# A change to a kernel

A Trainium2 kernel in Tile. Each change is traced through the code before it is run; then its result is given, and at the end why.

## The inputs

From the reference program:

~~~python
D_MODEL = 1024
BATCH = 1
SEQ = 256
DEPTH = 2
HEAD_DIM = 64
ROPE_THETA = 10000.0
RET_HEADS = 4
RET_DK = 64
RET_DV = 64
RET_CHUNK = 128
SWA_Q_HEADS = 6
SWA_KV_HEADS = 2
SWA_WINDOW = 128
SWA_BLOCK = 128
MLA_HEADS = 6
MLA_Q_RANK = 384
MLA_KV_RANK = 256
MLA_NOPE = 64
MLA_ROPE = 32
MLA_V = 64
MLA_BLOCK = 128
RET_W = RET_HEADS * RET_DV
SWA_W = SWA_Q_HEADS * HEAD_DIM
MLA_W = MLA_HEADS * MLA_V
D_MIX = RET_W + SWA_W + MLA_W
IN_SIZES = (
    RET_HEADS * RET_DK,
    RET_HEADS * RET_DK,
    RET_W,
    RET_W,
    SWA_Q_HEADS * HEAD_DIM,
    SWA_KV_HEADS * HEAD_DIM,
    SWA_KV_HEADS * HEAD_DIM,
    MLA_Q_RANK,
    MLA_KV_RANK,
    MLA_ROPE,
)
IN_COLS = sum(IN_SIZES)
N_EXPERTS = 16
N_GROUPS = 4
EXPERTS_PER_GROUP = N_EXPERTS // N_GROUPS
TOP_K = 2
D_EXPERT = 256
DEEPNORM_ALPHA = (2 * DEPTH) ** 0.25
DEEPNORM_BETA = (8 * DEPTH) ** -0.25
LN_EPS = 1e-5
RMS_EPS = 1e-6
NEG_INF = -1e30
N_HEADS = 8
N_KV_HEADS = 2
GQA_GROUP = N_HEADS // N_KV_HEADS
def setup_inputs(seed=0):
    out = dict(first_inputs(seed))
    for name, value in second_inputs(seed + 1).items():
        if name != "x":
            out[name + "_2"] = value
    return out
def setup_inputs(seed=0):
    import zlib
    import numpy as np
    out = dict(_drawn_inputs(seed))
    spreads = {}
    factors = {'ret_gn_w': 8.0,
     'swa_sinks': 8.0,
     'mla_q_norm_w': 5.607,
     'mla_kv_norm_w': 5.541,
     'b_gate_2': 8.0,
     'attn_sink_2': 23.925}
    for name, (base, spread) in spreads.items():
        noise = np.random.default_rng([zlib.crc32(name.encode()), seed]).standard_normal(out[name].shape)
        drawn = base * np.exp(spread * noise) if base else spread * noise
        out[name] = __import__('jax').numpy.asarray(drawn.astype(out[name].dtype))
    for name, factor in factors.items():
        out[name] = (out[name] * factor).astype(out[name].dtype)
    return out
~~~

## The kernel

This version passes the check below. Parts that the changes do not touch are left out, as marked.

~~~python
import math
from collections import namedtuple
from contextlib import ExitStack
import numpy as np
import concourse.bass as bass
import concourse.tile as tile
from concourse import mybir
from concourse._compat import with_exitstack
F32 = mybir.dt.float32
F32R = mybir.dt.float32r
BF16 = mybir.dt.bfloat16
I32 = mybir.dt.int32
AF = mybir.ActivationFunctionType
ALU = mybir.AluOpType
PSUM = bass.MemoryType.PSUM
P = 128
T = 256
D = 1024
KT = 8
NL = 2
NE = 16
DFF = 2816
NF = DFF // P
ALPHA = float((2 * NL) ** 0.25)
LN_EPS = 1e-5
RMS_EPS = 1e-6
NEG = -1e30
RAW = 2048
PIECE = 1024
GATES_AHEAD = 4
TAIL = 3
WARM = (24, 12, 60, 20)
LAG = 2
AFFINE_AT = (5, 7, 9, 11)
SCORES_AHEAD = 1
POOL_STEPS = ((0, 1, 2, 3, 4, 5, 19, 21, 27, 29, 31), (0, 2, 4, 5, 6, 7), (0, 1, 2, 3, 4, 5), (0, 1, 2, 3, 4, 5), (0, 1, 2, 3, 4, 5))
PHASE = {"cq": 0, "gu": 1, "f1w1": 2, "qk2": 3, "f2w1": 4}
SWA_PERM = [0, 3, 1, 4, 2, 5]
GQA_PERM = [0, 4, 1, 5, 2, 6, 3, 7]
ROT_ORDER = [*range(8), *range(16, 40), *range(8, 16), *range(40, 64)]
OUT_ORDER = [5, 6, 7, 0, 1, 2, 3, 4]
def recipe():
    segs = []
    def wide(name, l, kts, n):
        for kt in kts:
            segs.append((name, l, kt * P, 0, n))
    def blocks(name, l, nkt, bs):
        for b in bs:
            for kt in range(nkt):
                segs.append((name, l, kt * P, b * P, P))
    for l in range(NL):
        if l == 0:
            for kt in range(0, 8, 2):
                wide("cq", l, range(kt, kt + 2), 384)
                segs.append(None)
        else:
            wide("cq", l, range(8), 384)
        wide("ckv", l, range(8), 288)
# ... lines 59 to 65 left out
        wide("wo", l, OUT_ORDER, D)
        segs.append(None)
        for e in range(NE):
            wide("gu", l * NE + e, range(8), 512)
            wide("dn", l * NE + e, range(2), D)
            segs.append(None)
    def ffn(i, l):
        for f in range(NF):
            blocks(f"f{i}w1", l, 8, [f])
            blocks(f"f{i}w3", l, 8, [f])
            wide(f"f{i}w2", l, [f], D)
# ... lines 77 to 80 left out
        for kt in range(8):
# ... lines 82 to 96 left out
    tiles = []
    cur, piece, width = [], [], 0
    def close_piece():
        nonlocal piece
        if piece:
            cur.append(piece)
            piece = []
    def close_tile():
        nonlocal cur, width
        close_piece()
        if cur:
            tiles.append(cur)
        cur, width = [], 0
# ... lines 110 to 169 left out
    tiles, total = layout()
# ... lines 171 to 179 left out
COLS = {}
# ... lines 181 to 188 left out
NCOLS = _n
REPS = {}
# ... lines 191 to 197 left out
NREPS = _n
ROWS = ["ln1_g", "ln1_b", "ln2_g", "ln2_b"]
# ... lines 200 to 219 left out
def constants():
# ... lines 221 to 234 left out
    def tables(period, half, inv):
        cs = np.ones((P, T), f)
        sn = np.zeros((P, T), f)
        ang = (pos[:, None] * inv[None, :]).astype(f)
        for m in range(P):
            d = m % period % half
            if d < len(inv):
                cs[m] = np.cos(ang[:, d])
                sn[m] = np.sin(ang[:, d]) * (-1.0 if m % period < half else 1.0)
        return [cs, sn]
# ... lines 245 to 262 left out
    c["cb1"] = np.concatenate(
        [kpe] + tables(64, 32, inv64) + [np.tile(g(ang32).T, (8, 1)) for g in (np.cos, np.sin)]
        + [zero, tri, upper, tri, dec.reshape(P, 4 * 384)],
        axis=1,
# ... lines 267 to 278 left out
        axis=1,
# ... lines 280 to 282 left out
class Weights:
    def __init__(self, nc, raw, pieces, flat):
        self.nc, self.raw, self.pieces, self.flat = nc, raw, pieces, flat
        self.tiles = layout()[0]
        self.loaded = []
        self.phase, self.step = 0, 0
        self.segs = self._run()
    def fill(self):
        off, w, t = self.tiles.pop(0)
        r = self.raw.tile([P, RAW], F32, name="raw", tag="raw")
        self.nc.sync.dma_start(out=r[:, :w], in_=self.flat[off : off + w * P].rearrange("(p c) -> p c", p=P))
        self.loaded.append((r, t))
    def _run(self):
        nc = self.nc
        while self.tiles or self.loaded:
# ... lines 298 to 301 left out
            for p in t:
# ... lines 303 to 308 left out
                hi = self.pieces.tile([P, PIECE], F32R, name="whi", tag="whi")
                lo = self.pieces.tile([P, PIECE], F32R, name="wlo", tag="wlo")
# ... lines 311 to 322 left out
    def pool_steps(self):
        return () if self.phase is None else POOL_STEPS[self.phase]
    def next(self, name):
        s, hi, lo = next(self.segs)
        assert s[0] == name, (s, name)
        return hi, lo
@with_exitstack
def build(ctx: ExitStack, tc: tile.TileContext, ap, tap=None, parts=("b1", "b2")):
    nc = tc.nc
    V, S, G, TE = nc.vector, nc.scalar, nc.gpsimd, nc.tensor
    tap = tap or (lambda name, t: None)
    cst = ctx.enter_context(tc.tile_pool(name="cst", bufs=1))
    rawp = ctx.enter_context(tc.tile_pool(name="rawp", bufs=6))
    piecep = ctx.enter_context(tc.tile_pool(name="piecep", bufs=5))
    t16 = ctx.enter_context(tc.tile_pool(name="t16", bufs=2))
    tok = ctx.enter_context(tc.tile_pool(name="tok", bufs=2))
    tiny = ctx.enter_context(tc.tile_pool(name="tiny", bufs=2))
    ps = ctx.enter_context(tc.tile_pool(name="ps", bufs=2, space=PSUM))
    def bank(tag, name):
        return ps.tile([P, 512], F32, name=name, tag=tag, bufs={"acc": 4, "mm": 2, "tr": 2}[tag])
    cperm = cst.tile([P, ap["cperm"].shape[1]], F32, name="cperm")
    cols = cst.tile([P, NCOLS], F32, name="cols")
    reps = cst.tile([P, NREPS], F32, name="reps")
    rw = cst.tile([P, KT, NE], F32, name="rw")
# ... lines 347 to 349 left out
    keyw = cperm[:, 924:928]
    cntw = cst.tile([P, 268], BF16, name="cntw")
    rb5 = cst.tile([P, NE], F32, name="rb5")
    zeros = cst.tile([P, 256], BF16, name="zeros")
    G.memset(zeros, 0.0)
    def col(name, l, j=None):
        o, w = COLS[name, l]
        return cols[:, o : o + w] if j is None else cols[:, o + j : o + j + 1]
    def rep(name, l):
        o, w = REPS[name, l]
        return reps[:, o : o + w]
    W = Weights(nc, rawp, piecep, ap["wflat"])
    def junk():
        return tiny.tile([P, 512], BF16, name="junk", tag="junk", bufs=1)
    def mm(out, lhsT, rhs, start, stop):
        return TE.matmul(out, lhsT=lhsT, rhs=rhs, start=start, stop=stop)
    def mm3(out, a, b, start, stop):
        mm(out, a[0], b[0], start, False)
        mm(out, a[0], b[1], False, False)
        mm(out, a[1], b[0], False, stop)
    def keep_clock(n):
        o = bank("mm", "idle")
        for _ in range(n):
            mm(o[:, :256], zeros[:, :P], zeros, True, True)
    def gemm_wide(name, x, nk, outs, order=None, nseg=1, tail=1):
        groups = [[i] for i in range(nk - tail)] + [list(range(nk - tail, nk))]
        for group in groups:
            ws = [[W.next(name) for s in range(nseg)] for i in group]
            for t in range(2):
                for i, w in zip(group, ws):
                    kt = order[i] if order else i
                    xa = tuple(h[:, kt, t * P : (t + 1) * P] for h in x[:2])
                    for s in range(nseg):
                        for o, c0, c1 in outs[t][s::nseg]:
                            mm3(o, xa, (w[s][0][:, c0:c1], w[s][1][:, c0:c1]), i == 0, i == nk - 1)
    def gemm_block(name, x, nk, out):
        for kt in range(nk):
            w = W.next(name)
            mm3(out, w, tuple(h[:, kt, :] for h in x[:2]), kt == 0, kt == nk - 1)
    def gemm_halves(name, x, nk, out):
        for kt in range(nk):
            hi, lo = W.next(name)
            mm(out, hi, x.both[:, :, kt, :], kt == 0, False)
            mm(out[:, :T], lo, x.high[:, kt, :], False, kt == nk - 1)
    def rsqrt_n(x, r, n, factor):
        i = tiny.tile([P, n], I32, name="rvi", tag="rv_i", bufs=2)
        y = tiny.tile([P, n], F32, name="rvy", tag="rv_y", bufs=2)
        a = tiny.tile([P, n], F32, name="rva", tag="rv_a", bufs=2)
        b = tiny.tile([P, n], F32, name="rvb", tag="rv_b", bufs=2)
        c1 = 0.703952253
        k = 1.0 / (c1 * c1)
        V.tensor_single_scalar(out=i, in_=x.bitcast(I32), scalar=1, op=ALU.arith_shift_right)
        V.tensor_scalar(out=y.bitcast(I32), in0=i, scalar1=-1.0, scalar2=float(0x5F1FFFF9), op0=ALU.mult, op1=ALU.add)
        V.tensor_tensor(out=a, in0=y, in1=y, op=ALU.mult)
        V.tensor_tensor(out=a, in0=a, in1=x, op=ALU.mult)
        V.scalar_tensor_tensor(out=b, in0=a, scalar=-2.38924456, in1=y, op0=ALU.add, op1=ALU.mult)
        V.tensor_tensor(out=a, in0=b, in1=b, op=ALU.mult)
        V.tensor_tensor(out=a, in0=a, in1=x, op=ALU.mult)
        V.scalar_tensor_tensor(out=y, in0=a, scalar=-k * 10.0 / 3.0, in1=a, op0=ALU.add, op1=ALU.mult)
        V.scalar_tensor_tensor(out=y, in0=y, scalar=5.0 * k * k, in1=b, op0=ALU.add, op1=ALU.mult)
        V.tensor_scalar(out=r, in0=y, scalar1=-c1 * 0.375 / (k * k) * factor, scalar2=None, op0=ALU.mult)
    def rsqrt(x, name, factor=1.0):
        i = tiny.tile([P, 1], I32, name=name + "i", tag="rs_i", bufs=4)
        y = tiny.tile([P, 1], F32, name=name + "y", tag="rs_y", bufs=4)
        a = tiny.tile([P, 1], F32, name=name + "a", tag="rs_a", bufs=4)
        y1 = tiny.tile([P, 1], F32, name=name + "y1", tag="rs_y1", bufs=4)
        r = tiny.tile([P, 1], F32, name=name + "r", tag="rs_r", bufs=8)
        V.tensor_single_scalar(out=i, in_=x.bitcast(I32), scalar=1, op=ALU.arith_shift_right)
        V.tensor_scalar(out=y.bitcast(I32), in0=i, scalar1=-1.0, scalar2=float(0x5F1FFFF9), op0=ALU.mult, op1=ALU.add)
        c1 = 0.703952253
        k = 1.0 / (c1 * c1)
        V.scalar_tensor_tensor(out=a, in0=y, scalar=x, in1=y, op0=ALU.mult, op1=ALU.mult)
        V.scalar_tensor_tensor(out=y1, in0=a, scalar=-2.38924456, in1=y, op0=ALU.add, op1=ALU.mult)
        V.scalar_tensor_tensor(out=a, in0=y1, scalar=x, in1=y1, op0=ALU.mult, op1=ALU.mult)
        V.scalar_tensor_tensor(out=y, in0=a, scalar=-k * 10.0 / 3.0, in1=a, op0=ALU.add, op1=ALU.mult)
        V.scalar_tensor_tensor(out=a, in0=y, scalar=5.0 * k * k, in1=y1, op0=ALU.add, op1=ALU.mult)
        V.tensor_scalar(out=r, in0=a, scalar1=-c1 * 0.375 / (k * k) * factor, scalar2=None, op0=ALU.mult)
        return r
    def split_evac(hi, lo, src, scale=None):
        if scale is None:
            S.copy(hi, src)
            V.tensor_tensor(out=lo, in0=src, in1=hi.bitcast(F32), op=ALU.subtract)
        else:
            S.activation(out=hi, in_=src, func=AF.Copy, scale=scale)
            V.scalar_tensor_tensor(
                out=lo, in0=src, scalar=scale, in1=hi.bitcast(F32), op0=ALU.mult, op1=ALU.subtract
            )
    def new_hl(name):
        t = t16.tile([P, 2, KT, T], F32R, name=name, tag="t16")
        return Split(t[:, 0], t[:, 1], t)
    def transpose_scaled(xn, hl, gain):
        hi, lo = hl.high, hl.low
        for k2 in range(KT // 2):
            tr = bank("tr", "trx")
            for j in range(2):
                kt = 2 * k2 + j
                for t in range(2):
                    TE.transpose(tr[:, j * T + t * P : j * T + (t + 1) * P], xn[:, t, kt * P : (kt + 1) * P], ident)
            for j in range(2):
                kt = 2 * k2 + j
                split_evac(hi[:, kt, :], lo[:, kt, :], tr[:, j * T : (j + 1) * T], gain[:, kt : kt + 1])
    def rms_T(h, gain, name, work, hl=None):
        if hl is None:
            hl = new_hl("xT_" + name)
            transpose_scaled(h, hl, gain)
        rs = [rms_scale(h, t, name) for t in range(2)]
        o = bank("tr", "rrow")
        for t in range(2):
            dg = work.tile([P, P], F32, name="dg", tag="dg", bufs=2)
            V.tensor_scalar(out=dg, in0=ident, scalar1=rs[t], scalar2=None, op0=ALU.mult)
            mm(o[:, t * P : (t + 1) * P], ones, dg, True, True)
        row = work.tile([P, T], F32, name="row", tag="row", bufs=2)
        S.copy(row, o[:, :T])
        return hl, rs, row
    def rms_scale(h, t, name):
        ss = tiny.tile([P, 2], F32, name="ss_" + name, tag="ss")
        for n in range(2):
            S.activation(out=junk(), in_=h[:, t, n * 512 : (n + 1) * 512], func=AF.Square, accum_out=ss[:, n : n + 1])
        m = tiny.tile([P, 1], F32, name="ms_" + name, tag="ms")
        V.tensor_scalar(out=m, in0=ss[:, 0:1], scalar1=ss[:, 1:2], scalar2=D * RMS_EPS, op0=ALU.add, op1=ALU.add)
        return rsqrt(m, name + str(t), D**0.5)
    def ln_stats(r, t, name):
        st = tiny.tile([P, 2, 6], F32, name="st_" + name, tag="bnst")
        mv = tiny.tile([P, 2], F32, name="mv_" + name, tag="bnmv")
        for n in range(2):
            V.bn_stats(out=st[:, n, :], in_=r[:, t, n * 512 : (n + 1) * 512])
        V.bn_aggr(out=mv, in_=st)
        ve = tiny.tile([P, 1], F32, name="ve_" + name, tag="bnve")
        V.tensor_scalar(out=ve, in0=mv[:, 1:2], scalar1=LN_EPS, scalar2=None, op0=ALU.add)
        return mv[:, 0:1], rsqrt(ve, name + str(t))
    def ln_hat(r, name):
        xh = tok.tile([P, 2, D], F32, name="xh_" + name, tag="tok")
        for t in range(2):
            mu, rs = ln_stats(r, t, name)
            nb = tiny.tile([P, 1], F32, name="nb_" + name, tag="bnnb")
            V.scalar_tensor_tensor(out=nb, in0=mu, scalar=-1.0, in1=rs, op0=ALU.mult, op1=ALU.mult)
            S.activation(out=xh[:, t, :512], in_=r[:, t, :512], func=AF.Identity, scale=rs, bias=nb)
            V.tensor_scalar(
                out=xh[:, t, 512:], in0=r[:, t, 512:], scalar1=mu, scalar2=rs, op0=ALU.subtract, op1=ALU.mult
            )
        return xh
    def affine_T(xh, hl, g, b, work):
        hi, lo = hl.high, hl.low
        for k2 in range(KT // 2):
            tr = bank("tr", "trx")
            for j in range(2):
                kt = 2 * k2 + j
                for t in range(2):
                    TE.transpose(tr[:, j * T + t * P : j * T + (t + 1) * P], xh[:, t, kt * P : (kt + 1) * P], ident)
            for j in range(2):
                kt = 2 * k2 + j
                affine_evac(hi[:, kt, :], lo[:, kt, :], tr[:, j * T : (j + 1) * T], g[:, kt : kt + 1], b[:, kt : kt + 1], work)
    def affine_evac(hi, lo, src, g, b, work):
        n = src.shape[-1]
        tmp = work.tile([P, n], F32, name="aff", tag=f"aff{n}", bufs=2)
        S.activation(out=hi, in_=src, func=AF.Identity, scale=g, bias=b)
        V.tensor_scalar(out=tmp, in0=src, scalar1=g, scalar2=b, op0=ALU.mult, op1=ALU.add)
        V.tensor_tensor(out=lo, in0=tmp, in1=hi.bitcast(F32), op=ALU.subtract)
    def softmax_head(work, sc, width, masks, scales, nsink, sink, name):
        tot = sum(width)
        pr = work.tile([P, tot], F32, name="pr_" + name, tag="pr", bufs=2)
        nm = work.tile([P, 2], F32, name="nm_" + name, tag="nm", bufs=4)
        den = work.tile([P, 2], F32, name="den_" + name, tag="den", bufs=4)
        rec = work.tile([P, 2], F32, name="rec_" + name, tag="rec", bufs=4)
        o = 0
        for t in range(2):
            c = slice(o, o + width[t])
            V.tensor_tensor_reduce(
                out=pr[:, c], in0=sc[:, c], in1=masks[t], scale=scales[t], scalar=nsink if nsink is not None else 3e38,
                op0=ALU.add, op1=ALU.min, accum_out=nm[:, t : t + 1],
            )
            S.activation(
# ... lines 522 to 524 left out
        if sink is not None:
            es = work.tile([P, 2], F32, name="es_" + name, tag="es", bufs=4)
            S.activation(out=es, in_=nm, func=AF.Exp, bias=sink, scale=1.0)
            V.tensor_tensor(out=den, in0=den, in1=es, op=ALU.add)
        V.reciprocal(out=rec, in_=den)
# ... lines 530 to 535 left out
    def copy_to(turn, out, src):
        return V.tensor_copy(out, src) if turn else S.copy(out, src)
    def swap_halves(src, dst):
        for p in range(0, P, 32):
            S.dma_start(out=dst[p : p + 32], in_=src[p ^ 32 : (p ^ 32) + 32])
    def rope(src, swapped, dst, cosT, sinT):
        shape = [P, src.shape[1], T]
        G.tensor_tensor(out=dst, in0=src, in1=cosT.unsqueeze(1).to_broadcast(shape), op=ALU.mult)
        V.tensor_tensor(out=swapped, in0=swapped, in1=sinT.unsqueeze(1).to_broadcast(shape), op=ALU.mult)
        return V.tensor_tensor(out=dst, in0=dst, in1=swapped, op=ALU.add)
    def attention1(l, x, hl, work, cb):
# ... lines 547 to 552 left out
        nsink = work.tile([P, 6], F32, name="nsink")
        V.tensor_scalar(out=nsink, in0=rep("sink1", l), scalar1=-1.0, scalar2=None, op0=ALU.mult)
        cq = work.tile([P, 2, 384], F32, name="cq", tag="cq")
        ckv = work.tile([P, 2, 288], F32, name="ckv", tag="ckv")
        kp4 = work.tile([P, 2, 128], F32, name="kp4")
        nrq = work.tile([P, 2], F32, name="nrq")
        oq = [bank("acc", f"oq{t}") for t in range(2)]
        gemm_wide("cq", hl, 8, [[(oq[t][:, :384], 0, 384)] for t in range(2)])
        ssq = work.tile([P, 2], F32, name="ssq")
# ... lines 562 to 567 left out
        sskv = work.tile([P, 2], F32, name="sskv")
        for t in range(2):
            S.activation(out=junk()[:, :256], in_=okv[t][:, :256], func=AF.Square, accum_out=sskv[:, t : t + 1])
            m = tiny.tile([P, 1], F32, name="mkv", tag="ms")
# ... lines 572 to 575 left out
        for t in range(2):
            m = tiny.tile([P, 1], F32, name="mq", tag="ms")
# ... lines 578 to 580 left out
        kr1 = work.tile([P, 2, 32], F32, name="kr1")
        kr2 = work.tile([P, 2, 32], F32, name="kr2")
        kr = ckv[:, :, 256:288]
        V.tensor_tensor(out=kr1, in0=kr, in1=kpe_t[:, :, 0, :], op=ALU.mult)
        V.tensor_tensor(out=kr2[:, :, 0:16], in0=kr[:, :, 16:32], in1=kpe_t[:, :, 1, 0:16], op=ALU.mult)
        V.tensor_tensor(out=kr2[:, :, 16:32], in0=kr[:, :, 0:16], in1=kpe_t[:, :, 1, 16:32], op=ALU.mult)
# ... lines 587 to 592 left out
        ct = work.tile([P, 2, 5, T], F32R, name="ct", tag="ct")
        cth, ctl = ct[:, 0], ct[:, 1]
        mq = work.tile([P, 6, T], F32, name="mq")
        mk = work.tile([P, 6, T], F32, name="mk")
# ... lines 597 to 607 left out
        rq8 = tok.tile([P, 8, T], F32, name="rq8", tag="tok")
# ... lines 609 to 616 left out
        vv = work.tile([P, 2, 384], F32, name="vv")
# ... lines 618 to 626 left out
        qr = work.tile([P, 2, T], F32, name="qr", tag="qr")
# ... lines 628 to 630 left out
        for b in range(2):
            t1 = work.tile([P, T], F32, name="rp1", tag="rp1", bufs=2)
# ... lines 633 to 648 left out
        mv = work.tile([P, 2, 384], F32, name="mv")
# ... lines 650 to 654 left out
        def attend(name, score, vals, masks, scales, sinks, nsinks, first):
            def scores(h):
                sc = bank("mm", "sc")
                score(h, sc)
                return sc
            sc = scores(0)
            for b in range(3):
                out = bank("tr", "po")
                for j in range(2):
# ... lines 664 to 670 left out
                    ptS = work.tile([P, 384], F32, name="ptS", tag="ptS", bufs=2)
# ... lines 672 to 676 left out
        def score(h, sc):
            mm(sc[:, 0:P], mq[:, h, :P], mk[:, h, :P], True, True)
            mm(sc[:, P : P + T], mq[:, h, P:], mk[:, h, :], True, True)
# ... lines 680 to 686 left out
        sqk = work.tile([P, 4, T], F32, name="sqk", tag="ct")
# ... lines 688 to 696 left out
        gg = work.tile([P, 2, 256], F32, name="gg", tag="cq")
        for t in range(2):
            th = work.tile([P, 256], F32, name="th", tag="rp1", bufs=2)
# ... lines 700 to 705 left out
        for h in range(4):
# ... lines 707 to 711 left out
            sT = work.tile([P, 384], F32, name="sT", tag="ptS", bufs=2)
# ... lines 713 to 718 left out
        ro = work.tile([P, 2, 256], F32, name="ro", tag="ckv")
        cen = work.tile([P, 2, 4, 64], F32, name="cen", tag="qr")
        mu = work.tile([P, 2, 4], F32, name="mu")
        va = work.tile([P, 2, 4], F32, name="va")
        rsg = work.tile([P, 2, 4], F32, name="rsg")
        for t in range(2):
            o3 = oret[t][:, :256].rearrange("p (h d) -> p h d", h=4)
            sq = work.tile([P, 4, 64], F32, name="sq", tag="pr", bufs=2)
# ... lines 727 to 731 left out
        V.tensor_scalar(out=va, in0=va, scalar1=1.0 / 64, scalar2=LN_EPS, op0=ALU.mult, op1=ALU.add)
# ... lines 733 to 742 left out
        def score(h, sc):
            r, b = slice(h % 2 * 64, h % 2 * 64 + 64), h // 2
            mm(sc[:, 0:P], sqk[r, b, :P], sqk[r, 3, :P], True, True)
            mm(sc[:, P : P + T], sqk[r, b, P:], sqk[r, 3, :], True, True)
# ... lines 747 to 755 left out
        def residual(t):
            for n in range(2):
                c = slice(n * 512, (n + 1) * 512)
                V.scalar_tensor_tensor(out=x[:, t, c], in0=x[:, t, c], scalar=ALPHA, in1=oo[t][n], op0=ALU.mult, op1=ALU.add)
            return x
        return residual, router
    def router_weights(l, work):
        gw = tiny.tile([P, KT, NE], F32, name="gw", tag="gw", bufs=1)
        bw = work.tile([P, 384], F32, name="bw", tag="pr", bufs=2)[:, :P].rearrange("p (k e) -> p k e", k=KT)
        bs = tiny.tile([P, 2, NE], F32, name="bs", tag="bs", bufs=1)
        sums = tiny.tile([P, 2, NE], F32, name="bsum", tag="bsum", bufs=1)
        G.tensor_tensor(out=gw, in0=rw, in1=col("ln1_g", l).unsqueeze(2).to_broadcast([P, KT, NE]), op=ALU.mult)
        G.tensor_tensor(out=bw, in0=rw, in1=col("ln1_b", l).unsqueeze(2).to_broadcast([P, KT, NE]), op=ALU.mult)
        V.tensor_reduce(out=bs[:, 0], in_=gw.rearrange("p k e -> p e k"), axis=mybir.AxisListType.X, op=ALU.add)
        V.tensor_reduce(out=bs[:, 1], in_=bw.rearrange("p k e -> p e k"), axis=mybir.AxisListType.X, op=ALU.add)
        o = bank("tr", "rws")
        mm(o[:, : 2 * NE], ones, bs.rearrange("p a e -> p (a e)"), True, True)
        V.tensor_scalar(out=sums[:, 0], in0=o[:, :NE], scalar1=1.0 / D, scalar2=None, op0=ALU.mult)
        V.tensor_copy(sums[:, 1], o[:, NE : 2 * NE])
        G.tensor_tensor(out=gw, in0=gw, in1=sums[:, 0:1].to_broadcast([P, KT, NE]), op=ALU.subtract)
        return gw, sums[:, 1]
    def route(rT, stats, router, work):
        gw, bs = router
        lg = bank("mm", "lg")
        lgs = work.tile([P, 2, NE], F32, name="lgs")
# ... lines 781 to 790 left out
        def w(shape, name):
            return work.tile([P] + shape, F32, name=name)
        TT, TS = V.tensor_tensor, V.tensor_scalar
        sc = w([2, 4, 4], "rsc")
        bi = w([2, 4, 4], "rbi")
        S.activation(out=sc.rearrange("p t g e -> p (t g e)"), in_=lgs.rearrange("p t e -> p (t e)"), func=AF.Tanh, scale=0.5)
# ... lines 797 to 806 left out
        V.tensor_reduce(out=gs.rearrange("p t g -> p (t g)"), in_=pr, axis=mybir.AxisListType.X, op=ALU.max)
        mx = w([2], "rmx")
        V.tensor_reduce(out=mx, in_=gs, axis=mybir.AxisListType.X, op=ALU.max)
        G1 = w([2, 4], "rG")
        Gb = work.tile([P, 2, 4], BF16, name="rGb")
# ... lines 812 to 814 left out
        V.tensor_reduce(out=mx, in_=gs, axis=mybir.AxisListType.X, op=ALU.max)
# ... lines 816 to 827 left out
        tot = w([4], "rtot")
        rk4 = w([2, 4], "rrk4")
        slot = w([2], "rslot")
        flat = lambda a: a.rearrange("p t g -> p (t g)")
        TT(out=flat(rk4), in0=flat(G1), in1=cn[:, :8], op=ALU.mult)
        V.tensor_reduce(out=slot, in_=rk4, axis=mybir.AxisListType.X, op=ALU.add)
        V.tensor_copy(tot, cn[:, 8:12])
        def gates():
            TS(out=sc, in0=sc, scalar1=0.5, scalar2=0.5, op0=ALU.mult, op1=ALU.add)
            pk = w([2, 4, 4], "rpk")
# ... lines 838 to 855 left out
            dn = w([2], "rdn")
            V.tensor_reduce(out=dn, in_=vs, axis=mybir.AxisListType.X, op=ALU.add)
            V.reciprocal(out=dn, in_=dn)
            TT(out=vs, in0=vs, in1=dn.unsqueeze(2).to_broadcast([P, 2, 4]), op=ALU.mult)
            return vs
        return G1, slot, tot, gates
    def moe(l, residual, router):
        with ExitStack() as es:
            work = es.enter_context(tc.tile_pool(name="moe", bufs=1))
            gb = work.tile([P, 2, D], F32, name="gb1")
            base = (4 * l) * D
            for j in range(2):
                nc.sync.dma_start(
                    out=gb[:, j, :], in_=ap["rows"][base + j * D : base + (j + 1) * D].partition_broadcast(P)
                )
            rT = work.tile([P, 2, KT, P], F32, name="rT", tag="m8")
            stats = []
            xs = [work.tile([P, 2, D], F32R, name=f"xs{t}", tag="hl8", bufs=2) for t in range(2)]
            def centre(t):
                mu, rs = stats[t]
                nb = tiny.tile([P, 1], F32, name="nb_ln1", tag="bnnb")
                V.scalar_tensor_tensor(out=nb, in0=mu, scalar=-1.0, in1=rs, op0=ALU.mult, op1=ALU.mult)
                for n in range(2):
                    c = slice(n * 512, (n + 1) * 512)
                    S.activation(out=r[:, t, c], in_=r[:, t, c], func=AF.Identity, scale=rs, bias=nb)
                    S.copy(xs[t][:, 0, c], r[:, t, c])
                    split = G.tensor_tensor(
                        out=xs[t][:, 1, c], in0=r[:, t, c], in1=xs[t][:, 0, c].bitcast(F32), op=ALU.subtract
                    )
                return split
            for t in range(2):
                r = residual(t)
                stats.append(ln_stats(r, t, "ln1"))
                for k4 in range(2):
                    tr = bank("acc", "trx")
                    for j in range(4):
                        kt = 4 * k4 + j
                        TE.transpose(tr[:, j * P : (j + 1) * P], r[:, t, kt * P : (kt + 1) * P], ident)
                    with tc.high_priority(offset=200):
                        S.copy(rT[:, t, 4 * k4 : 4 * k4 + 4, :].rearrange("p k s -> p (k s)"), tr)
                if t == 0:
                    centre(0)
            G1, slot, tot, late = route(rT, stats, router, work)
            split = centre(1)
            tap(f"G{l}", G1)
            pm = work.tile([P, 2, 4, P], F32R, name="pm")
            for t in range(2):
                routed = V.tensor_scalar(
                    out=pm[:, t].rearrange("p g s -> p (g s)"), in0=iota, scalar1=slot[:, t : t + 1],
                    scalar2=None, op0=ALU.is_equal,
                )
            xgh = t16.tile([P, KT, 512], F32R, name="xgh", tag="t16")
            xgl = t16.tile([P, KT, 512], F32R, name="xgl", tag="t16")
            o0 = bank("tr", "ogu")
            for kt in range(KT + LAG):
                if kt < KT:
                    c = slice(kt * P, (kt + 1) * P)
                    o = bank("mm" if kt % 3 == 2 else "acc", "og")
                    for q in range(2):
                        for t in range(2):
                            mm(o, xs[t][:, q, c], pm[:, t].rearrange("p g s -> p (g s)"), t + q == 0, t + q == 2)
                    affine_evac(
                        xgh[:, kt, :], xgl[:, kt, :], o, col("ln1_g", l, kt), col("ln1_b", l, kt), work
                    )
                if kt >= LAG:
                    i = kt - LAG
                    with tc.issue_after(split.ins):
                        w = W.next("gu")
                    mm3(o0, (xgh[:, i, :P], xgl[:, i, :P]), w, i == 0, i == KT - 1)
            gates = late()
            tap(f"gates{l}", gates)
            def gate_up(e, half=None):
                g = e // 4
                o = bank("tr", "ogu")
                for kt in range(KT):
                    c = slice(g * P, (g + 1) * P)
                    w = W.next("gu")
                    mm3(o, (xgh[:, kt, c], xgl[:, kt, c]), w, kt == 0, kt == KT - 1)
                    if kt == 3 and half:
                        half()
                return o
            mi = work.tile([P, 2], I32, name="mi")
            mf = work.tile([P, 4], F32, name="mf")
            m1 = work.tile([P, 2], F32, name="m1")
# ... lines 940 to 944 left out
            V.tensor_reduce(out=m1[:, 0:1], in_=tot, axis=mybir.AxisListType.X, op=ALU.max)
            V.tensor_scalar(out=mf, in0=tot, scalar1=128.5, scalar2=None, op0=ALU.is_gt)
            V.tensor_tensor(out=mf, in0=mf, in1=keyw, op=ALU.mult)
            V.tensor_reduce(out=m1[:, 1:2], in_=mf, axis=mybir.AxisListType.X, op=ALU.add)
            V.tensor_scalar(out=m1[:, 1:2], in0=m1[:, 1:2], scalar1=-4.0, scalar2=16.0, op0=ALU.mult, op1=ALU.add)
            V.tensor_scalar(out=m1[:, 1:2], in0=m1[:, 1:2], scalar1=12.0, scalar2=None, op0=ALU.min)
            V.tensor_copy(mi, m1)
            most = nc.values_load(mi[0:1, 0:1], min_val=0, max_val=T)
            group = nc.values_load(mi[0:1, 1:2], engines=[mybir.EngineType.SP], min_val=0, max_val=12)
            with tc.If(most > P):
                overflow(l, xs, gates, G1, slot, acc, group, work)
            gp = bank("mm", "gp")
            for g in range(4):
                for t in range(2):
                    mm(gp[:, g * 4 : (g + 1) * 4], pm[:, t, g, :].bitcast(F32), gates[:, t, :], t == 0, t == 1)
            gsl = work.tile([P, 16], F32, name="gsl")
            V.tensor_copy(gsl, gp[:, :16])
            pT = work.tile([P, 4, T], F32R, name="pT")
# ... lines 963 to 971 left out
            def down(e, hh, w):
                nonlocal ya
                g, j = e // 4, e % 4
                for f in range(2):
                    for n in range(2):
                        c = slice(n * 512, (n + 1) * 512)
                        a = tuple(x[:, f * P : (f + 1) * P] for x in hh)
                        mm3(ya[n], a, (w[f][0][:, c], w[f][1][:, c]), j == 0 and f == 0, j == 3 and f == 1)
                if j == 3:
                    y = work.tile([P, 2, D], F32R, name="ysp", tag="hl8", bufs=2)
                    for n in range(2):
                        c = slice(n * 512, (n + 1) * 512)
                        split_evac(y[:, 0, c], y[:, 1, c], ya[n])
                    for t in range(2):
                        for n in range(2):
                            c = slice(n * 512, (n + 1) * 512)
                            mm(acc[t][n], pT[:, g, t * P : (t + 1) * P], y[:, 0, c], False, False)
                            mm(acc[t][n], pT[:, g, t * P : (t + 1) * P], y[:, 1, c], False, g == 3)
            def turn(o, a):
                for f in range(2):
                    TE.transpose(o[:, f * P : (f + 1) * P], a[:, f * P : (f + 1) * P], ident)
                hh = work.tile([P, 2, 256], F32R, name="hh", tag="hh", bufs=2)
                split_evac(hh[:, 0, :], hh[:, 1, :], o[:, :256])
                return hh[:, 0, :], hh[:, 1, :]
            def finish(e, o, wd):
                sl = work.tile([P, 256], F32, name="sl", tag="sl", bufs=2)
                a = work.tile([P, 256], F32, name="a", tag="a", bufs=2)
                S.activation(out=sl, in_=o[:, :256], func=AF.Silu)
                V.scalar_tensor_tensor(
                    out=a, in0=o[:, 256:], scalar=gsl[:, e : e + 1], in1=sl, op0=ALU.mult, op1=ALU.mult
                )
                return e, (o, a), wd
            pend = finish(0, o0, [W.next("dn") for _ in range(2)])
            for e in range(1, NE + 1):
                hh = []
                if e < NE:
                    o = gate_up(e, lambda: hh.extend(turn(*pend[1])))
                    wd = [W.next("dn") for _ in range(2)]
                else:
                    hh.extend(turn(*pend[1]))
                if pend[0] % 4 == 0:
# ... lines 1013 to 1016 left out
                if e in AFFINE_AT:
                    t, j = divmod(AFFINE_AT.index(e), 2)
                    op = ALU.add if j else ALU.mult
                    with tc.issue_after(W.on_pool.ins):
                        G.tensor_tensor(out=r[:, t, :], in0=r[:, t, :], in1=gb[:, j, :], op=op)
            keep_clock(WARM[2])
            r2 = tok.tile([P, 2, D], F32, name="r2", tag="tok")
            for t in range(2):
                for n in range(2):
                    c = slice(n * 512, (n + 1) * 512)
                    V.scalar_tensor_tensor(
                        out=r2[:, t, c], in0=r[:, t, c], scalar=ALPHA, in1=acc[t][n], op0=ALU.mult, op1=ALU.add
                    )
            tap(f"r2_{l}", r2)
        return r2
    def overflow(l, xs, gates, G1, slot, acc, first, work):
        with tc.tile_pool(name="ovf", bufs=1) as ov:
            rk = ov.tile([P, 2], F32, name="rk")
            gi = ov.tile([P, 2, 4], F32, name="gi")
            for t in range(2):
                V.tensor_tensor(out=gi[:, t], in0=G1[:, t], in1=iota[:, ::P], op=ALU.mult)
            V.tensor_reduce(out=rk, in_=gi, axis=mybir.AxisListType.X, op=ALU.add)
            V.tensor_tensor(out=rk, in0=slot, in1=rk, op=ALU.subtract)
            V.tensor_scalar(out=rk, in0=rk, scalar1=-128.0, scalar2=None, op0=ALU.add)
            pm = ov.tile([P, 2, P], F32R, name="opm")
            for t in range(2):
                V.tensor_scalar(out=pm[:, t, :], in0=iota[:, :P], scalar1=rk[:, t : t + 1], scalar2=None, op0=ALU.is_equal)
            xy = work.tile([P, 2, D], F32, name="oxy", tag="m8")
            x, y = xy[:, 0].rearrange("p (k s) -> p k s", k=KT), xy[:, 1]
            for kt in range(KT):
                o = bank("mm", "oog")
                c = slice(kt * P, (kt + 1) * P)
                for t in range(2):
                    mm(o[:, :P], xs[t][:, 0, c], pm[:, t, :], t == 0, False)
                    mm(o[:, :P], xs[t][:, 1, c], pm[:, t, :], False, t == 1)
                S.activation(
                    out=x[:, kt, :], in_=o[:, :P], func=AF.Identity, scale=col("ln1_g", l, kt), bias=col("ln1_b", l, kt)
                )
            gp = bank("mm", "ogp")
            for t in range(2):
                mm(gp[:, :4], pm[:, t, :].bitcast(F32), gates[:, t, :], t == 0, t == 1)
            gs = ov.tile([P, 4], F32, name="ogs")
            V.tensor_copy(gs, gp[:, :4])
            pT = ov.tile([P, 2, P], F32, name="opT")
# ... lines 1061 to 1066 left out
            for j in range(4):
                def load(c0):
                    q0, c = P * (c0 // RAW * RAW), c0 % RAW
                    n = min(RAW, 6144 - c0 // RAW * RAW)
                    part = view[bass.ds(first + j, 1), q0 : q0 + P * n].rearrange("a (p c) -> p (a c)", p=P)
                    w = ov.tile([P, 512], F32, name="ow", tag="ow", bufs=1)
                    nc.sync.dma_start(out=w, in_=part[:, c : c + 512])
                    return w
# ... lines 1075 to 1077 left out
                sl = ov.tile([P, 256], F32, name="osl", tag="osl")
# ... lines 1079 to 1083 left out
                aT = ov.tile([P, 256], F32, name="oaT", tag="oaT")
# ... lines 1085 to 1098 left out
    def ffn(i, h, l, work, hl=None):
        hl, rs, row = rms_T(h, col(f"f{i}n", l), f"f{i}", work, hl)
        acc = [[bank("acc", f"f{t}{n}") for n in range(2)] for t in range(2)]
        pend = None
        def down(*steps):
            for t in range(2):
                for f, hh, w in steps:
                    a = tuple(x[:, t * P : (t + 1) * P] for x in hh)
                    for n in range(2):
                        c = slice(n * 512, (n + 1) * 512)
                        mm3(acc[t][n], a, (w[0][:, c], w[1][:, c]), f == 0, f == NF - 1)
        for f in range(NF):
# ... lines 1111 to 1117 left out
            sl = work.tile([P, T], F32, name="fsl", tag="rp1", bufs=2)
            hp = work.tile([P, T], F32, name="fhp", tag="w1k", bufs=2)
            vl = work.tile([P, T], F32, name="fvl", tag="rp1", bufs=2)
            hh = work.tile([P, 2, T], F32R, name="fhh", tag="w2k", bufs=2)
# ... lines 1122 to 1133 left out
        hn = tok.tile([P, 2, D], F32, name=f"h{i}", tag="tok")
        for t in range(2):
            hr = tiny.tile([P, 1], F32, name="hr", tag="hr")
# ... lines 1137 to 1141 left out
    def mixer(h, l, work, cb):
        cos16, sin16 = cb[:, 0:256], cb[:, 256:512]
        m0, m1 = cb[:, 512:768], cb[:, 768:1024]
        pool = cb[:, 1024:2112].rearrange("p (s w t) -> p s w t", s=2, w=4)
        hl, rs, row = rms_T(h, col("mixn", l), "mx", work)
        nsink = work.tile([P, 8], F32, name="nsink2")
        V.tensor_scalar(out=nsink, in0=rep("sink2", l), scalar1=-1.0, scalar2=None, op0=ALU.mult)
        hb = work.tile([P, 16], F32, name="hb")
        V.tensor_scalar(out=hb, in0=col("bgate", l), scalar1=0.5, scalar2=None, op0=ALU.mult)
        pw = work.tile([P, 4, P], F32, name="pw")
        S.dma_start(out=pw, in_=ap["poolw"][:, l])
        nsc = work.tile([P, 2], F32, name="nsc")
        for t in range(2):
            V.tensor_scalar(out=nsc[:, t : t + 1], in0=rs[t], scalar1=-0.125, scalar2=None, op0=ALU.mult)
        q = work.tile([P, 5, T], F32, name="q2", tag="pTm")
        qr = work.tile([P, 5, T], F32, name="q2r")
# ... lines 1158 to 1164 left out
        swapped = work.tile([P, 5, T], F32, name="q2s", tag="vp")
# ... lines 1166 to 1178 left out
        vp = work.tile([P, 2, 640], F32, name="vp", tag="vp")
# ... lines 1180 to 1184 left out
        aT = work.tile([P, 2, 4, T], F32R, name="aT", tag="aT")
        def scores(i):
            b, j = divmod(i, 2)
            sc = bank("acc", "sc2")
            for t in range(2):
                o, c = sc[:, t * T : (t + 1) * T], slice(t * P, (t + 1) * P)
                mm(o, qs[j][:, b, c], ks[:, j], True, False)
                mm(o, qs[j][half[j], b, c], kl[half[j]], False, True)
            return sc
        sc = [scores(i) for i in range(SCORES_AHEAD)]
        for b in range(4):
            out = bank("tr", "po2")
            for j in range(2):
# ... lines 1198 to 1209 left out
                ptS = work.tile([P, 512], F32, name="ptS2", tag="w2k", bufs=2)
# ... lines 1211 to 1215 left out
        pT = work.tile([P, 2, 4, T], F32R, name="pTm", tag="pTm")
        for g in range(4):
# ... lines 1218 to 1222 left out
            pl = work.tile([P, T], F32, name="pl", tag="w1k", bufs=2)
# ... lines 1224 to 1227 left out
        def gate(m):
            o = bank("mm", "ogt")
            gemm_block("ga", hl, 8, o[:, :T])
            gemm_block("gb", hl, 8, o[:, T:])
            gt = work.tile([P, 512], F32, name="gt", tag="gt", bufs=GATES_AHEAD)
            V.tensor_tensor(
                out=gt.rearrange("p (b t) -> p b t", b=2), in0=row.unsqueeze(1).to_broadcast([P, 2, T]),
                in1=o.rearrange("p (b t) -> p b t", b=2), op=ALU.mult,
            )
            S.activation(out=gt[:, :T], in_=gt[:, :T], func=AF.Tanh, scale=0.5, bias=hb[:, m : m + 1])
            S.activation(out=gt[:, T:], in_=gt[:, T:], func=AF.Tanh, scale=0.5, bias=hb[:, 8 + m : 9 + m])
            gts[m] = gt
        def branch(m):
            o = bank("mm", "obr")
            gemm_block("bra", (aT[:, 0], aT[:, 1]), 4, o[:, :T])
            gemm_block("brp", (pT[:, 0], pT[:, 1]), 4, o[:, T:])
            mg = work.tile([P, 512], F32, name="mg", tag="w2k", bufs=2)
            V.scalar_tensor_tensor(out=mg, in0=gts.pop(m), scalar=1.0, in1=o, op0=ALU.add, op1=ALU.mult)
            ms = work.tile([P, T], F32, name="msum", tag="w1k", bufs=2)
            G.tensor_tensor(out=ms, in0=mg[:, :T], in1=mg[:, T:], op=ALU.add)
            split_evac(ml[0][:, m, :], ml[1][:, m, :], ms, 0.5)
# ... lines 1249 to 1257 left out
        hn = tok.tile([P, 2, D], F32, name="hmx", tag="tok")
# ... lines 1259 to 1263 left out
    xT = tok.tile([P, KT, T], F32, name="x0T", tag="tok")
# ... lines 1265 to 1276 left out
    V.tensor_scalar(out=rb5, in0=rep("rbias", 0), scalar1=0.5, scalar2=None, op0=ALU.add)
    x = tok.tile([P, 2, D], F32, name="x0", tag="tok")
    for l in range(NL):
        with tc.tile_pool(name="at1", bufs=1) as work:
            cb = work.tile([P, ap["cb1"].shape[1]], F32, name="cb1")
            residual, router = attention1(l, x, hl, work, cb)
        r2 = moe(l, residual, router)
        xh = ln_hat(r2, "ln2")
        with tc.tile_pool(name="ln2w", bufs=1) as work:
            gf = work.tile([P, 2, KT], F32, name="gf")
# ... lines 1287 to 1293 left out
            gb = work.tile([P, 2, D], F32, name="gb2")
# ... lines 1295 to 1297 left out
            x = tok.tile([P, 2, D], F32, name="x2", tag="tok")
            for t in range(2):
                E = V if l + 1 == NL and t else G
# ... lines 1301 to 1304 left out
    with tc.tile_pool(name="b2", bufs=1) as work:
        cb = work.tile([P, ap["cb2"].shape[1]], F32, name="cb2")
        S.dma_start(out=cb, in_=ap["cb2"])
# ... lines 1308 to 1314 left out
        fg = work.tile([P, D], F32, name="fg", tag="aT")
        S.dma_start(out=fg, in_=ap["rows"][4 * NL * D : (4 * NL + 1) * D].partition_broadcast(P))
        y = tok.tile([P, 2, D], F32, name="y", tag="tok")
# ... lines 1318 to 1346 left out
def kernel(**inputs):
# ... lines 1348 to 1351 left out
    for name, v in host_arrays(inputs).items():
        arrays[f"in_{name}_dram"] = v
        ap[name] = nc.dram_tensor(f"in_{name}_dram", v.shape, mybir.dt.from_np(v.dtype), kind="ExternalInput").ap()
    ap["out"] = nc.dram_tensor("out_0_dram", (T, D), F32, kind="ExternalOutput").ap()
# ... lines 1356 to 1360 left out
~~~

## The check

Each version is built for the chip and then run in the instruction-level simulator with its race detector on. The run must end, and the outputs must be finite and agree with the reference within bounds. A version can fail by a data race, a semaphore race, a deadlock, NaN or inf, wrong values, a read of memory that it has not written, or a refusal by the build. The simulator fills memory that was never written with NaN and refuses most reads of bytes that still belong to an earlier tile. Tile gives a tile its slot at its first write; tiles of one tag take their slots in the order in which the code first writes them, while other ready work may be reordered; a deadlock over slots is found when the kernel is built.

## Change 1, to the kernel above

~~~diff
--- before.py
+++ after.py
@@ -31,7 +31,8 @@
 TAIL = 3
 WARM = (24, 12, 60, 20)
 LAG = 2
-AFFINE_AT = (5, 7, 9, 11)
+SEED_AT = 4
+AFFINE_AT = (1, 1, 2, 3)
 SCORES_AHEAD = 1
 POOL_STEPS = ((0, 1, 2, 3, 4, 5, 19, 21, 27, 29, 31), (0, 2, 4, 5, 6, 7), (0, 1, 2, 3, 4, 5), (0, 1, 2, 3, 4, 5), (0, 1, 2, 3, 4, 5))
 PHASE = {"cq": 0, "gu": 1, "f1w1": 2, "qk2": 3, "f2w1": 4}
@@ -468,24 +469,24 @@
         m = tiny.tile([P, 1], F32, name="ms_" + name, tag="ms")
         V.tensor_scalar(out=m, in0=ss[:, 0:1], scalar1=ss[:, 1:2], scalar2=D * RMS_EPS, op0=ALU.add, op1=ALU.add)
         return rsqrt(m, name + str(t), D**0.5)
-    def ln_stats(r, t, name):
+    def ln_stats(r, name):
         st = tiny.tile([P, 2, 6], F32, name="st_" + name, tag="bnst")
         mv = tiny.tile([P, 2], F32, name="mv_" + name, tag="bnmv")
         for n in range(2):
-            V.bn_stats(out=st[:, n, :], in_=r[:, t, n * 512 : (n + 1) * 512])
+            V.bn_stats(out=st[:, n, :], in_=r[n])
         V.bn_aggr(out=mv, in_=st)
         ve = tiny.tile([P, 1], F32, name="ve_" + name, tag="bnve")
         V.tensor_scalar(out=ve, in0=mv[:, 1:2], scalar1=LN_EPS, scalar2=None, op0=ALU.add)
-        return mv[:, 0:1], rsqrt(ve, name + str(t))
+        return mv[:, 0:1], rsqrt(ve, name)
     def ln_hat(r, name):
         xh = tok.tile([P, 2, D], F32, name="xh_" + name, tag="tok")
         for t in range(2):
-            mu, rs = ln_stats(r, t, name)
+            mu, rs = ln_stats(r[t], name + str(t))
             nb = tiny.tile([P, 1], F32, name="nb_" + name, tag="bnnb")
             V.scalar_tensor_tensor(out=nb, in0=mu, scalar=-1.0, in1=rs, op0=ALU.mult, op1=ALU.mult)
-            S.activation(out=xh[:, t, :512], in_=r[:, t, :512], func=AF.Identity, scale=rs, bias=nb)
+            S.activation(out=xh[:, t, :512], in_=r[t][0], func=AF.Identity, scale=rs, bias=nb)
             V.tensor_scalar(
-                out=xh[:, t, 512:], in0=r[:, t, 512:], scalar1=mu, scalar2=rs, op0=ALU.subtract, op1=ALU.mult
+                out=xh[:, t, 512:], in0=r[t][1], scalar1=mu, scalar2=rs, op0=ALU.subtract, op1=ALU.mult
             )
         return xh
     def affine_T(xh, hl, g, b, work):
@@ -885,7 +886,7 @@
                 return split
             for t in range(2):
                 r = residual(t)
-                stats.append(ln_stats(r, t, "ln1"))
+                stats.append(ln_stats([r[:, t, n * 512 : (n + 1) * 512] for n in range(2)], f"ln1{t}"))
                 for k4 in range(2):
                     tr = bank("acc", "trx")
                     for j in range(4):
@@ -934,25 +935,11 @@
                     if kt == 3 and half:
                         half()
                 return o
-            mi = work.tile([P, 2], I32, name="mi")
-            mf = work.tile([P, 4], F32, name="mf")
-            m1 = work.tile([P, 2], F32, name="m1")
             acc = [[bank("acc", f"ya{t}{n}") for n in range(2)] for t in range(2)]
             for t in range(2):
                 for n in range(2):
                     for c in range(0, 512, 256):
                         mm(acc[t][n][:, c : c + 256], zeros[:, :P], zeros, c == 0, False)
-            V.tensor_reduce(out=m1[:, 0:1], in_=tot, axis=mybir.AxisListType.X, op=ALU.max)
-            V.tensor_scalar(out=mf, in0=tot, scalar1=128.5, scalar2=None, op0=ALU.is_gt)
-            V.tensor_tensor(out=mf, in0=mf, in1=keyw, op=ALU.mult)
-            V.tensor_reduce(out=m1[:, 1:2], in_=mf, axis=mybir.AxisListType.X, op=ALU.add)
-            V.tensor_scalar(out=m1[:, 1:2], in0=m1[:, 1:2], scalar1=-4.0, scalar2=16.0, op0=ALU.mult, op1=ALU.add)
-            V.tensor_scalar(out=m1[:, 1:2], in0=m1[:, 1:2], scalar1=12.0, scalar2=None, op0=ALU.min)
-            V.tensor_copy(mi, m1)
-            most = nc.values_load(mi[0:1, 0:1], min_val=0, max_val=T)
-            group = nc.values_load(mi[0:1, 1:2], engines=[mybir.EngineType.SP], min_val=0, max_val=12)
-            with tc.If(most > P):
-                overflow(l, xs, gates, G1, slot, acc, group, work)
             gp = bank("mm", "gp")
             for g in range(4):
                 for t in range(2):
@@ -987,6 +974,24 @@
                             c = slice(n * 512, (n + 1) * 512)
                             mm(acc[t][n], pT[:, g, t * P : (t + 1) * P], y[:, 0, c], False, False)
                             mm(acc[t][n], pT[:, g, t * P : (t + 1) * P], y[:, 1, c], False, g == 3)
+            def other_windows():
+                mi = work.tile([P, 2], I32, name="mi")
+                mf = work.tile([P, 4], F32, name="mf")
+                m1 = work.tile([P, 2], F32, name="m1")
+                V.tensor_reduce(out=m1[:, 0:1], in_=tot, axis=mybir.AxisListType.X, op=ALU.max)
+                V.tensor_scalar(out=mf, in0=tot, scalar1=128.5, scalar2=None, op0=ALU.is_gt)
+                V.tensor_tensor(out=mf, in0=mf, in1=keyw, op=ALU.mult)
+                V.tensor_reduce(out=m1[:, 1:2], in_=mf, axis=mybir.AxisListType.X, op=ALU.add)
+                V.tensor_scalar(out=m1[:, 1:2], in0=m1[:, 1:2], scalar1=-4.0, scalar2=16.0, op0=ALU.mult, op1=ALU.add)
+                V.tensor_scalar(out=m1[:, 1:2], in0=m1[:, 1:2], scalar1=12.0, scalar2=None, op0=ALU.min)
+                V.tensor_copy(mi, m1)
+                most = nc.values_load(mi[0:1, 0:1], min_val=0, max_val=T)
+                group = nc.values_load(mi[0:1, 1:2], engines=[mybir.EngineType.SP], min_val=0, max_val=12)
+                with tc.If(most > P):
+                    overflow(l, xs, gates, G1, slot, acc, group, work)
+            def seed(t):
+                for n in range(2):
+                    S.activation(out=acc[t][n], in_=r[:, t, n * 512 : (n + 1) * 512], func=AF.Copy, scale=ALPHA)
             def turn(o, a):
                 for f in range(2):
                     TE.transpose(o[:, f * P : (f + 1) * P], a[:, f * P : (f + 1) * P], ident)
@@ -1009,6 +1014,10 @@
                     wd = [W.next("dn") for _ in range(2)]
                 else:
                     hh.extend(turn(*pend[1]))
+                if e == SEED_AT:
+                    seed(0)
+                    seed(1)
+                    other_windows()
                 if pend[0] % 4 == 0:
                     ya = [bank("mm", f"yg{n}") for n in range(2)]
                 down(pend[0], hh, pend[2])
@@ -1020,15 +1029,7 @@
                     with tc.issue_after(W.on_pool.ins):
                         G.tensor_tensor(out=r[:, t, :], in0=r[:, t, :], in1=gb[:, j, :], op=op)
             keep_clock(WARM[2])
-            r2 = tok.tile([P, 2, D], F32, name="r2", tag="tok")
-            for t in range(2):
-                for n in range(2):
-                    c = slice(n * 512, (n + 1) * 512)
-                    V.scalar_tensor_tensor(
-                        out=r2[:, t, c], in0=r[:, t, c], scalar=ALPHA, in1=acc[t][n], op0=ALU.mult, op1=ALU.add
-                    )
-            tap(f"r2_{l}", r2)
-        return r2
+        return acc
     def overflow(l, xs, gates, G1, slot, acc, first, work):
         with tc.tile_pool(name="ovf", bufs=1) as ov:
             rk = ov.tile([P, 2], F32, name="rk")
~~~

### Trace

1. The diff, hunk by hunk.
- Constants: `SEED_AT = 4` is new, and `AFFINE_AT` goes from `(5, 7, 9, 11)` to `(1, 1, 2, 3)`.
- `ln_stats` takes a list of two halves `r[n]`. `ln_hat` reads `r[t][0]` and `r[t][1]`. Tags `bnst`, `bnmv`, `bnve`, `bnnb`, `tok`.
- `moe` calls `ln_stats` with two SBUF slices of `r`.
- The `mi`/`mf`/`m1` block and `tc.If(most > P)` are removed from their place after the zero matmuls into `acc`.
- `other_windows()` holds that block, and `seed(t)` writes `ALPHA * r` into the PSUM banks `acc[t][n]` on ScalarE.
- Both are called at `e == SEED_AT`, before `ya = [bank("mm", ...)]` and `down`.
- `r2` is removed. `moe` returns `acc` (tag "acc", 4 banks), which `ln_hat` now reads.

2. First `ln_stats` call. `r[n]` is `r[:, t, n*512:(n+1)*512]`, shape [128, 512], the same bytes as before. Names become "ln10" and "ln11", which equals the old `name + str(t)` passed to `rsqrt`. The tags are explicit, so slot sharing is unchanged.

3. The affine step on `r`. The unchanged lines are:
`if e in AFFINE_AT:`
`t, j = divmod(AFFINE_AT.index(e), 2)`
`op = ALU.add if j else ALU.mult`
`G.tensor_tensor(out=r[:, t, :], in0=r[:, t, :], in1=gb[:, j, :], op=op)`
`gb[:, 0]` is loaded from `base = (4 * l) * D` and `gb[:, 1]` from `base + D`. With `ROWS = ["ln1_g", "ln1_b", "ln2_g", "ln2_b"]` these are the ln1 gain and bias.
Old tuple: e=5 gives index 0, (t0, mult); e=7 index 1, (t0, add); e=9 index 2, (t1, mult); e=11 index 3, (t1, add). That is four instructions.

4. New tuple `(1, 1, 2, 3)`, run by hand over `range(1, NE + 1)`.
- e=1: `index(1)` returns the first match, 0, so `divmod(0, 2)` = (0, 0) and t0 is multiplied by the gain. The test is an `if`, so it fires once.
- e=2: index 2, (1, 0), t1 multiplied by the gain.
- e=3: index 3, (1, 1), bias added to t1.
- e=4 to 16: none.
Index 1, the pair (t0, add), is never reached. Three instructions are emitted instead of four.

5. Is the bias added to `r[:, 0, :]` elsewhere? `centre(t)` writes `r` with `scale=rs, bias=nb`, which only normalises. `affine_evac(xgh..., col("ln1_g", l, kt), col("ln1_b", l, kt))` applies the affine to the gathered expert input, not to `r`. The diff's last hunk shows the `G.tensor_tensor` line unchanged, and the lines between `down(pend[0], ...)` and `if e in AFFINE_AT` are not shown as altered. `seed(0)` therefore copies `ALPHA * xhat * g` for tokens 0 to 127, while the old `r2` held `ALPHA * (xhat * g + b) + acc`. The term `ALPHA * ln1_b` (ALPHA = 4^0.25 = 1.414) is missing for half the tokens in both layers. The bias varies per feature, so the mean subtraction in ln2 removes only its average.

6. Does the lost term matter? `first_inputs` is left out, so the values of `ln1_b` are not visible. The passing kernel loads the row by DMA and adds it, and `router_weights` folds it into `bw`. It is treated as a live input. An all-zero `ln1_b` would hide the omission.

7. Order of seed against affine. The affine steps sit at the end of trips e=1, 2, 3, and `seed` is traced in trip 4. Tile tracks the read of `r` after the GpSimd writes. The earlier affine writes also follow the reads of `r` in `centre` and the transposes, while `xs` holds its own copy. No race arises here.

8. Seed in PSUM: overwritten or accumulated? The zero matmuls run `mm(acc[t][n][:, c : c + 256], zeros[:, :P], zeros, c == 0, False)`. At c=0 `first_mm` clears the bank's bits and sets columns 0 to 255. At c=256 the write finds clear bits, overwrites and sets columns 256 to 511. The Trainium skill, "PSUM — Partial Sum Buffer", states that ScalarE writes leave the bits alone and that a matmul without `first_mm` adds onto engine-written data where the bit is set. It warns that a non-zero seed is lost where a `first_mm` left the bit clear. Here all 512 columns on 128 partitions are set, and every later printed write to `acc` in `down` has `start` False. The seed is kept. The write is fp32, a 4-byte dtype, with an SBUF source, which is legal for ScalarE.

9. Does the seed erase partial sums? At trip e, `pend[0]` is e−1. `down` touches `acc` only when `j == 3`: first for expert 3, which is trip e=4, after the seed in program order. Later ones fall on trips 8, 12 and 16. `overflow` follows both seeds as well. Before the seed `acc` holds only zeros.

10. Slots inside the moved `overflow`. It asks for `bank("mm", "oog")` and `bank("mm", "ogp")`, and "mm" has 2 slots. `ya` takes both at trip e=1 (`pend[0] % 4 == 0`), is written by `down(0)` to `down(3)`, and is read by `split_evac(y..., ya[n])` in `down(3)`, which is traced after the `If`. The `If` block is scheduled as one unit, so `oog` needs an "mm" slot while both are held by tiles whose last users come later in the code. Previously the block ran before `ya` existed. The language rules for how Tile allots slots inside a conditional body are the deciding matter, so the chain is followed on the stated rule: a tile gets its slot at first write, in code order per tag. The order is yg0, yg1, then `oog`. Releasing yg0 needs `down(3)`. Its `mm3` into `ya` and `split_evac` into `y` do not depend on the block by data. But `y` has tag "hl8" with `bufs=2`, and both slots are held by `xs[0]` and `xs[1]`, which `overflow` reads in `mm(o[:, :P], xs[t][:, 0, c], ...)`. So `oog` waits for `ya`, `ya` waits for `y`, `y` waits for an `xs` slot, and `xs` waits for the matmuls into `oog`. The cycle is closed, whatever `most` is at run time, since slots are assigned at build.

11. Remaining places. `ln_hat` reads PSUM with one tensor input per instruction (`bn_stats`, `activation`, `tensor_scalar`), which is legal. Tile serialises same-bank pairs of two engines within a tile. Dropping `r2` eases tag "tok". `keep_clock` uses "mm", not "acc". The `rT` slot ("m8") is free after `route`.

12. Weighing. Two faults stand. The missing bias for t=0 would give finite wrong values, but only after a run. The slot cycle of step 10 (`oog` → `ya` → `ysp` → `xs` → `oog`) rests on printed lines and `bufs` counts, holds on every schedule, and is met when the kernel is built. The forecast is a deadlock over slots, with wrong values next in line.

Verdict before the run: it deadlocks (chance of passing: 3 in 100).

### Result

The version deadlocked.

~~~text
DeadlockException: Deadlock detected!
Tile oog_2191 (needed by I-2176, BassTileConditionalBlock from kernel.py::990) is waiting for a slot of tag 'mm' of pool 'ps' (bufs=2); all of that tag's slots are held by yg0_1905, yg1_1906.
Tile ysp_2462 (needed by I-2463, InstTensorCopy from kernel.py::431) is waiting for a slot of tag 'hl8' of pool 'moe' (bufs=2); all of that tag's slots are held by xs0_1466, xs1_1467.
Tile whi_2613 (needed by I-2615, InstTensorCopy from kernel.py::312) is waiting for a slot of tag 'whi' (without tag= or offset=, a tile's tag is its name) of pool 'piecep' (bufs=5); all of that tag's slots are held by whi_2130, whi_2134, whi_2531, whi_2535, whi_2609.
Tile raw_2759 (needed by I-2760, InstDMACopy from kernel.py::294) is waiting for a slot of tag 'raw' (without tag= or offset=, a tile's tag is its name) of pool 'rawp' (bufs=6); all of that tag's slots are held by raw_2607, raw_2634, raw_2661, raw_2683, raw_2710, raw_2737.
Tile hh_2658 (needed by I-2659, InstTensorCopy from kernel.py::431) is waiting for a slot of tag 'hh' (without tag= or offset=, a tile's tag is its name) of pool 'moe' (bufs=2); all of that tag's slots are held by hh_2504, hh_2582.
If the tiles on a line above must be live at the same time, raise bufs= for their tag or give some of them another tag.
  line 1357, in kernel: with tile.TileContext(nc) as tc:
~~~

## Trying a fix

Step 10 found it: `oog_2191` waits on `yg0_1905` and `yg1_1906`, and `ysp_2462` on `xs0_1466` and `xs1_1467`. The windows must run between two `ya` pairs, with group 0's `y` outside "hl8". Steps 4 and 5's lost bias for t=0 needs curing too.

~~~diff
--- before.py
+++ after.py
@@ -966,5 +966,5 @@
                         mm3(ya[n], a, (w[f][0][:, c], w[f][1][:, c]), j == 0 and f == 0, j == 3 and f == 1)
                 if j == 3:
-                    y = work.tile([P, 2, D], F32R, name="ysp", tag="hl8", bufs=2)
+                    y = work.tile([P, 2, D], F32R, name="ysp", tag="hl8" if g else "m8", bufs=2 if g else 1)
                     for n in range(2):
                         c = slice(n * 512, (n + 1) * 512)
@@ -1018,4 +1018,5 @@
                     seed(0)
                     seed(1)
+                if e == SEED_AT + 1:
                     other_windows()
                 if pend[0] % 4 == 0:
@@ -1024,6 +1025,5 @@
                 if e < NE:
                     pend = finish(e, o, wd)
-                if e in AFFINE_AT:
-                    t, j = divmod(AFFINE_AT.index(e), 2)
+                for t, j in [divmod(i, 2) for i, at in enumerate(AFFINE_AT) if at == e]:
                     op = ALU.add if j else ALU.mult
                     with tc.issue_after(W.on_pool.ins):
~~~

At trip 5 the first `ya` pair is already evacuated and the next not yet written, so `oog` gets an "mm" slot. Group 0's `y` takes the 8 KiB "m8" slot between `rT` and `oxy`, so no space is added, and `xs` may stay live. All four affine steps precede the seed. Left-out lines of `overflow` may want other slots, and the simulator may treat a ScalarE seed inside an open accumulation group differently; both seem unlikely. Chance of passing: 80 in 100.

The patched version passed the check.

The pass confirms that the build orders every slot and that the values agree; the patched version was not run on a chip. The patch cures the deadlock. "must run between two `ya` pairs" is too strong: before the first pair would also do, with all affine steps and the seed ahead of it. The windows now come a trip later, after group 0's `down`, and `oxy` waits for group 0's `y`. The affine hunk was not tested alone.

## Why change 1 failed

The deciding rule comes from the code's `bufs` counts and the message: a tile waits until a holder of its tag is released. In the kernel before the change the block stood ahead of the expert loop, so `ya` held nothing yet, and no `ysp` had to be written before `xs` was last read.

On a chip. The build stops while the instructions are being ordered, so no program exists and nothing reaches a chip.

The trace in hindsight. The forecast was right, and step 10 decided it. Step 10 rested on an assumption about slots inside a conditional body; the message settles it, since `oog_2191` is needed by the `BassTileConditionalBlock`. The second fault, steps 4 and 5, recounts: `(1, 1, 2, 3)` emits three of four affine steps and skips index 1. Its effect on values was never run alone; the patched version keeps the tuple and loops over its indices, so it emits all four. Step 6 rested on the left-out `first_inputs`, and step 8 could not see the writes to `acc` in `overflow`.

To carry over. When a conditional block is moved, list the tags it allocates and the tiles holding every slot of them at that point, then check whether releasing those holders needs, at any remove, a result of the block or a slot of a tile that the block still reads.
